# A change to a kernel

A Trainium2 kernel in raw Bass. Each change is traced through the code before it is run; then its result is given, and at the end why.

## The inputs

From the reference program:

~~~python
D_MODEL = 1024
BATCH = 1
SEQ = 256
DEPTH = 2
N_MIXERS = 3
N_HEADS = 8
HEAD_DIM = D_MODEL // N_HEADS
ROT_DIM = HEAD_DIM // 4
ROPE_THETA = 500000.0
MOBA_BLOCK = 256
MOBA_TOPK = 3
Q_CHUNK = 16
POOL_WINDOWS = (2, 4, 8, 16)
N_POOL_GROUPS = len(POOL_WINDOWS)
POOL_GROUP_DIM = D_MODEL // N_POOL_GROUPS
CONV_WIDTH = 3
D_FF = 4 * D_MODEL
NORM_EPS = 1e-6
NEG_INF = -1e30
CHUNK = 64
N_A_LAYERS = DEPTH // 2
N_B_LAYERS = DEPTH - N_A_LAYERS
MLA_HEADS = 8
Q_LORA = 384
KV_LORA = 256
NOPE_DIM = 128
ROPE_DIM = 64
V_DIM = 128
ROPE_THETA_2 = 10000.0
Q_BLOCK = 128
B_HEADS = 16
B_HEAD_DIM = 64
LEFT_CHUNKS = 8
BAND = (LEFT_CHUNKS + 1) * CHUNK
MAX_REL = 256
REL_TABLE = MAX_REL + CHUNK
D_FF_2 = -(-8 * D_MODEL // (3 * 256)) * 256
EPS = 1e-6
_drawn_inputs = setup_inputs
def setup_inputs(seed=0):
    out = dict(first_inputs(seed))
    for name, value in second_inputs(seed + 1).items():
        if name != "x":
            out[name + "_2"] = value
    return out
def setup_inputs(seed=0):
    import zlib
    import numpy as np
    out = dict(_drawn_inputs(seed))
    spreads = {}
    factors = {'norm_mix': 4.478, 'mla_g_q_2': 4.225, 'b_rel_table_2': 3.767}
    for name, (base, spread) in spreads.items():
        noise = np.random.default_rng([zlib.crc32(name.encode()), seed]).standard_normal(out[name].shape)
        drawn = base * np.exp(spread * noise) if base else spread * noise
        out[name] = __import__('jax').numpy.asarray(drawn.astype(out[name].dtype))
    for name, factor in factors.items():
        out[name] = (out[name] * factor).astype(out[name].dtype)
    return out
~~~

## The kernel

This version passes the check below. Parts that the changes do not touch are left out, as marked.

~~~python
from contextlib import ExitStack
import concourse.bass as bass
from concourse import mybir
F32 = mybir.dt.float32
F32R = mybir.dt.float32r
I32 = mybir.dt.int32
ALU = mybir.AluOpType
ACT = mybir.ActivationFunctionType
P = 128
T = 256
TT = T // P
D = 1024
# ... lines 13 to 15 left out
W = 2048
SLOTS = 4
HALF = 512
# ... lines 19 to 32 left out
C_IDENT = 0
# ... lines 34 to 42 left out
        first = len(CHUNKS)
# ... lines 44 to 46 left out
        first = len(CHUNKS)
# ... lines 48 to 54 left out
        first = len(CHUNKS)
# ... lines 56 to 83 left out
def place():
    ffn = {AT["ffn0"] + m for m in range(2, 3 * NF)} | {AT["ffn1"] + m for m in range(2, 3 * NF)}
    slot, prev, nth = [], [], []
    last = [-SLOTS + s for s in range(SLOTS)]
    count = [0] * SLOTS
# ... lines 89 to 96 left out
SLOT, PREV, NTH = place()
def due(cursor, w_o, h):
    return h >= 3 and PREV[cursor] < w_o + max(0, (h - 4) // 2)
ROWS = ["mix0", "mlp0", "mix1", "pool_scale", "mlp1", "final", "pre0", "lora", "post0", "fpre0",
        "fpost0", "kvsrc", "pre1", "post1", "fpre1", "fpost1"]
ROW = {name: i for i, name in enumerate(ROWS)}
ROW_SLOTS = 3
NORMS = ["mix0", "mlp0", "mix1", "mlp1", "final", "pre0", "lora", "post0", "fpre0", "fpost0",
         "kvsrc", "post1", "fpre1", "fpost1"]
NORM = {name: i for i, name in enumerate(NORMS)}
def two_blocks(nc, a, out):
    with ExitStack() as ctx:
        def sb(name, shape, dt=F32):
            return ctx.enter_context(nc.sbuf_tensor(name, shape, dt))
        def sem(name):
            return ctx.enter_context(nc.semaphore(name))
        raw = sb("raw", [P, SLOTS, W])
        whi = sb("whi", [P, SLOTS, W], F32R)
        wlo = sb("wlo", [P, SLOTS, W], F32R)
        x = sb("x", [P, TT, D])
        xs = sb("xs", [P, TT, D])
        junk = sb("junk", [P, D])
        act_hi = sb("act_hi", [P, KT, T], F32R)
        act_lo = sb("act_lo", [P, KT, T], F32R)
        rows = sb("rows", [P, ROW_SLOTS, D])
# ... lines 122 to 137 left out
        scale_row = sb("scale_row", [P, T])
# ... lines 139 to 154 left out
        V = xs
        V2 = arena[:, 2048:4096].rearrange("p (t n) -> p t n", t=TT)
        ident = const[:, C_IDENT:C_IDENT + P]
# ... lines 158 to 160 left out
        ps = ctx.enter_context(nc.psum_tensor("ps", [P, 8 * HALF], F32))
        def bank(b, lo=0, hi=HALF):
            return ps[:, b * HALF + lo:b * HALF + hi]
        w_loaded = [sem(f"w_loaded{s}") for s in range(SLOTS)]
        hi_ready = sem("hi_ready")
        lo_ready = sem("lo_ready")
        w_used = sem("w_used")
        row_loaded = [sem(f"row_loaded{s}") for s in range(ROW_SLOTS)]
        first_row_loaded = sem("first_row_loaded")
        first_half_loaded = sem("first_half_loaded")
        first_half_hi = sem("first_half_hi")
# ... lines 172 to 177 stand in the diff
        bias_loaded = [sem(f"bias_loaded{s}") for s in range(8)]
        bias_free = sem("bias_free")
        bias_edge = sem("bias_edge")
        bias_ready = sem("bias_ready")
        out_stored = sem("out_stored")
        chain = sem("chain")
        angle_ready = sem("angle_ready")
        trig_ready = sem("trig_ready")
        x_ready = sem("x_ready")
# ... lines 187 to 189 left out
        xs_ready = sem("xs_ready")
# ... lines 191 to 244 left out
        XR = {"mix0": 0, "mlp0": 1, "mix1": 2, "mlp1": 3, "final": 4, "pre0": 5, "fpre0": 6,
              "kvsrc": 7, "pre1": 7, "fpre1": 8}
        TURN = {"mix0": 0, "mlp0": 1, "mlp1": 2, "pre0": 3, "lora": 4, "fpre0": 5, "kvsrc": 6,
                "pre1": 7, "fpre1": 8}
        XSR = {"mix0": 0, "mlp0": 1, "mix1": 2, "mlp1": 3, "pre0": 4, "lora": 5, "fpre0": 6,
               "kvsrc": 7, "pre1": 8, "fpre1": 9}
        ACTN = {"mix0": 0, "mlp0": 1, "mix1": 2, "mlp1": 3, "pre0": 4, "lora": 5, "fpre0": 6,
                "kvsrc": 7, "pre1": 8, "fpre1": 9}
        ACC = {"wo": 0, "mlp0": 1, "mlp1": 2, "mwo": 3, "ffn0": 4, "bwo": 5, "ffn1": 6}
# ... lines 254 to 260 stand in the diff
            h, t = (p % 2, p // 2) if name in BY_TILES else (p // 2, p % 2)
            return h, t, slice(h * HALF, (h + 1) * HALF)
        def act_quarter(acts, name, p):
            h, t, _ = quarter(name, p)
            return acts[:, 4 * h:4 * h + 4, t * P:(t + 1) * P]
        def by_token(ap):
            return ap.rearrange("p (f t) -> p f t", t=T)
        scales_2 = scale_row[:, :].unsqueeze(1).broadcast_to([P, 2, T])
        def lora_acc(t, lo, hi):
            at = (2 * t + 1) * HALF - 352
# ... lines 271 to 275 left out
        w_qkv = a["attn_w_qkv"][0].rearrange("(h k p) (n f) -> h n p k f", h=2, p=P, f=HALF)
# ... lines 277 to 283 left out
        def source(kind, i):
            if kind == "qkv":
                return w_qkv[i % 2, QKV_ORDER[i // 2]]
            if kind == "wo":
                return two_rows(a["attn_w_o"][0])[i]
            if kind == "pool":
                return a["pool_w"][0].rearrange("g (k p) f -> p (g k) f", p=P)
            if kind == "wa":
                return two_rows(a["mla_w_a_2"][0])[i]
            if kind == "uqr":
                return a["mla_w_uq_2"][0].rearrange("(k p) (h d) -> p k h d", p=P, d=192)[:, :, :, 128:192]
            if kind == "uq":
                return a["mla_w_uq_2"][0].rearrange("(k p) (h d) -> p k h d", p=P, d=192)[:, :, 4 * i:4 * i + 4, 0:128]
            if kind == "ukv":
                return a["mla_w_ukv_2"][0].rearrange("(k p) (n f) -> n p k f", p=P, f=1024)[i]
            if kind == "mwo":
                return two_rows(a["mla_w_o_2"][0])[i]
            if kind == "kvk":
                return a["w_kv_shared_2"].rearrange("(k p) (n f) -> n p k f", p=P, f=FC)[i]
            if kind == "kvv":
                return a["w_kv_shared_2"].rearrange("(h k p) (n f) -> h n p k f", h=2, p=P, f=HALF)[i % 2, 2 + i // 2]
            if kind == "bq":
                return a["b_w_q_2"][0].rearrange("(k p) (n f) -> n p k f", p=P, f=FC)[i]
            if kind == "bwo":
                return two_rows(a["b_w_o_2"][0])[i]
            return {"up": w_up1, "down": w_down1, "gate2": w_gate2, "up2": w_up2,
                    "down2": w_down2}[kind][i[0], i[1]]
        row_source = {
            "mix0": a["norm_mix"][0:1, :], "mlp0": a["norm_mlp"][0:1, :], "mix1": a["norm_mix"][1:2, :],
# ... lines 313 to 315 left out
            "fpre0": a["ffn_pre_g_2"][0:1, :], "fpost0": a["ffn_post_g_2"][0:1, :],
            "kvsrc": a["kv_src_g_2"].rearrange("(a n) -> a n", a=1),
            "pre1": a["attn_pre_g_2"][1:2, :], "post1": a["attn_post_g_2"][1:2, :],
            "fpre1": a["ffn_pre_g_2"][1:2, :], "fpost1": a["ffn_post_g_2"][1:2, :],
# ... lines 320 to 322 left out
        for r, name in enumerate(ROWS):
            seen[r % ROW_SLOTS] += 0 if name == "mix0" else 32 if name == "lora" else 16
            ROW_LANDED[name] = seen[r % ROW_SLOTS]
        def row(name, lo=0, hi=D):
            return rows[:, ROW[name] % ROW_SLOTS, lo:hi]
        def wait_row(eng, name):
            if name == "mix0":
                eng.wait_ge(first_row_loaded, 16)
# ... lines 331 to 333 left out
        def _(sp):
            def load(c, s, src, width, freed):
                if freed is not None:
                    sp.wait_ge(lo_ready, freed)
                sp.dma_start(raw[:, s, 0:width].rearrange("p (k f) -> p k f", f=src.shape[-1]), src)\
                  .then_inc(w_loaded[s], 16)
            def load_one(c):
                kind, i, width = CHUNKS[c]
                if kind in ("uq", "uqr"):
                    s, n = SLOT[c], QL // P
                    sp.wait_ge(lo_ready, PREV[c] + 1)
                    src = source(kind, i)
                    dst = raw[:, s, 0:width].rearrange("p (k h d) -> p k h d", k=n, d=src.shape[-1])
                    for k in range(n):
                        sp.dma_start(dst[:, k], src[:, k]).then_inc(w_loaded[s], 16)
# ... lines 349 to 360 stand in the diff
                    sp.dma_start(const[:, C_CAUSAL:NCONST], a["const"][:, C_CAUSAL:NCONST])\
                      .then_inc(masks_loaded, 16)
            for layer in range(2):
                n0 = AT[f"mlp{layer}"]
                for m in range(3):
                    load_one(n0 + m)
                with sp.Fori(0, (NM - 2) // 2) as i:
                    for j in range(4):
                        c = n0 + 3 + j
                        src = w_up1[layer, i * 2 + 2 + j // 2] if j % 2 == 0 else w_down1[layer, i * 2 + 1 + j // 2]
                        sp.wait_ge(lo_ready, i * 4 + (c - 3))
                        sp.dma_start(raw[:, SLOT[c], :].rearrange("p (k f) -> p k f", f=src.shape[-1]), src)\
                          .then_inc(w_loaded[SLOT[c]], 16)
                load_one(n0 + 31)
                if layer == 0:
                    load_one(AT["pool"])
            for c in range(AT["wa"], AT["ffn0"]):
                load_one(c)
            for layer in range(2):
                n0 = AT[f"ffn{layer}"]
                for m in range(4):
                    load_one(n0 + m)
                with sp.Fori(1, NF - 1) as i:
                    for j, src in enumerate((w_down2[layer, i - 1], w_gate2[layer, i + 1], w_up2[layer, i + 1])):
                        c = n0 + 4 + j
                        sp.wait_ge(lo_ready, i * 3 + (c - 3 + 1 - 3))
                        sp.dma_start(raw[:, SLOT[c], :].rearrange("p (k f) -> p k f", f=src.shape[-1]), src)\
                          .then_inc(w_loaded[SLOT[c]], 16)
                load_one(n0 + 31)
                load_one(n0 + 32)
                if layer == 0:
                    for c in range(AT["kvk"], AT["ffn1"]):
                        load_one(c)
            for t in range(TT):
                for h in range(2):
                    sp.wait_ge(x_ready, 4 * 9 + 2 * t + h + 1)
                    cols = slice(h * HALF, (h + 1) * HALF)
                    sp.dma_start(out[0, t * P:(t + 1) * P, cols], x[:, t, cols]).then_inc(out_stored, 16)
            sp.wait_ge(out_stored, 16 * 2 * TT)
# ... lines 400 to 405 left out
        BOTH = "both token tiles"
# ... lines 407 to 417 left out
        def _(pool):
            def load_row(name):
# ... lines 420 to 423 left out
                if name == "lora":
                    pool.dma_start(rows[:, s, 0:QL], a["mla_g_q_2"][0:1, :].partition_broadcast(P)
                                 .rearrange("q a n -> q (a n)")).then_inc(row_loaded[s], 16)
                    pool.dma_start(rows[:, s, QL:QL + KVL], a["mla_g_kv_2"][0:1, :].partition_broadcast(P)
                                 .rearrange("q a n -> q (a n)")).then_inc(row_loaded[s], 16)
                else:
                    pool.dma_start(rows[:, s, :], row_source[name].partition_broadcast(P)
# ... lines 431 to 444 left out
            pool.wait_ge(hi_ready, 2)
# ... lines 446 to 460 left out
        def post_stats(act, sum_squares, root, name, done, acc):
# ... lines 462 to 464 left out
            act.wait_ge(w_used, done)
            sum_squares(name, 1, ps[:, D:2 * D], D)
            root(name, 1)
        def copy_heads(act, i):
            n = QKV_ORDER[i]
            dst = qT if n < 2 else kT
            for b in range(2):
                act.wait_ge(heads_turned, 2 * i + b + 1)
                h = 4 * (n % 2) + 2 * b
                nc.scalar.activation(dst[:, h:h + 2, :].rearrange("p h t -> p (h t)"),
                                     bank(4 + 2 * (i % 2) + b), ACT.Copy).then_inc(heads_copied, 1)
# ... lines 476 to 480 left out
        def _(act):
            cursor = [0]
# ... lines 483 to 487 left out
            def hi_part(s, width, loaded, freed):
                act.wait_ge(w_loaded[s], loaded)
                if freed is not None:
                    act.wait_ge(w_used, freed)
                nc.scalar.activation(whi[:, s, 0:width], raw[:, s, 0:width], ACT.Copy).then_inc(hi_ready, 1)
# ... lines 493 to 496 left out
            def hi_half():
                q = cursor[0]
                s, n = SLOT[q], half_done[0]
                if n == 0:
                    act.wait_ge(w_loaded[s], 16 * NTH[q])
# ... lines 502 to 504 left out
                if n:
                    ins.then_inc(hi_ready, 1)
# ... lines 507 to 517 left out
            def root(name, t, width=1):
                count = 2 if t is BOTH else 1
                act.wait_ge(var_ready, 2 * NORM[name] + (2 if t is BOTH else t + 1))
                nc.scalar.activation(norm_stat(name, t, 2, 0, width), norm_stat(name, t, 1, 0, width),
                                     ACT.Sqrt).then_inc(root_ready, count)
            def stats(name):
                for t in range(TT):
                    act.wait_ge(x_ready, x_done(name, t))
# ... lines 526 to 529 left out
            def copy_turned(name, parts=range(4)):
                for p in parts:
                    act.wait_ge(turned, 4 * TURN[name] + p + 1)
                    nc.scalar.activation(act_quarter(act_hi, name, p), bank(4 + p).rearrange("p (k t) -> p k t", t=P),
                                         ACT.Copy).then_inc(act_hi_ready, 1)
# ... lines 535 to 548 left out
            def copy_out(at, k):
                act.wait_ge(at.mixed, k + 1)
                nc.scalar.activation(act_hi[:, k, :], bank(7, 0, T), ACT.Copy).then_inc(at.o_hi, 1)
            def attention(at, w_o, fill):
                for h in range(at.heads + 3):
# ... lines 554 to 564 left out
                    if due(cursor[0], w_o, h):
# ... lines 566 to 576 left out
            def mlp_layer(f, layer):
# ... lines 578 to 583 left out
                def tail(i, first, last=False):
# ... lines 585 to 587 left out
                    nc.scalar.activation((last_hhi if last else hhi)[:, :, :].rearrange("p k t -> p (k t)"), hf, ACT.Copy)\
# ... lines 589 to 592 left out
                extra = cursor[0] - (n0 + 3)
                with act.Fori(0, (NM - 2) // 2) as n:
                    for u in range(2):
                        i = n * 2 + 1 + u
                        head(i, False)
                        for m in (3 + 2 * u + extra, 4 + 2 * u + extra):
                            c = n0 + m
                            hi_part(SLOT[c], W, n * 16 + 16 * NTH[c], n * 4 + (c - 3))
                        tail(i, False)
                cursor[0] = n0 + 31 + extra
                assert cursor[0] == n0 + 32
# ... lines 604 to 606 left out
            def ffn_layer(f):
# ... lines 608 to 613 left out
                def tail(i, first, last=False):
# ... lines 615 to 617 left out
                    nc.scalar.activation((last_hhi if last else hhi)[:, :, :].rearrange("p k t -> p (k t)"), hf, ACT.Copy)\
                        .then_inc(f.hi_done, 1)
                def part(c, n):
                    hi_part(SLOT[c], W, n * 16 + 16 * (NTH[c] - 1), n * 3 + (c - 2 - 3))
                hi_before(n0 + 1)
                assert cursor[0] == n0 + 4, (cursor[0], n0)
# ... lines 624 to 626 left out
                    part(n0 + 4, i)
                    head(i, False)
                    part(n0 + 5, i)
                    part(n0 + 6, i)
                    tail(i, False)
                cursor[0] = n0 + 31
                hi_next()
                hi_next()
                head(NF - 1, False)
# ... lines 636 to 650 stand in the diff
            nc.scalar.activation(sin[:, :, :], red[:, :, :], ACT.Sin).then_inc(trig_ready, 1)
            act.wait_ge(angle_ready, 2)
            nc.scalar.activation(cos[:, :, :], red2[:, :, :], ACT.Sin).then_inc(trig_ready, 1)
            act.wait_ge(scale_ready, 2)
            def copy_qkv(i):
                n = QKV_ORDER[i]
                hi_before(2 * i + 1)
                act.wait_ge(w_used, 2 * i + 2)
                dst = qk_tok[:, 0, n * HALF:(n + 1) * HALF] if n < 4 else V[:, 0, (n - 4) * HALF:(n - 3) * HALF]
                nc.scalar.activation(dst, bank(2 * (i % 2)), ACT.Copy, scale=norm_stat("mix0", 0, 6))\
# ... lines 661 to 673 left out
            copy_turned("mlp0")
# ... lines 675 to 678 left out
            for b in range(4):
                act.wait_ge(pooled, b + 1)
                nc.scalar.activation(act_hi[:, 2 * b:2 * b + 2, :].rearrange("p k t -> p (k t)"), bank(4 + b),
                                     ACT.Copy).then_inc(act_hi_ready, 1)
            hi_before(AT["pool"])
            copy_turned("mlp1")
# ... lines 685 to 687 left out
            copy_turned("pre0", (0, 1))
            hi_before(AT["wa"])
            stats("final")
            copy_turned("pre0", (2,))
            for t in range(TT):
                act.wait_ge(x_ready, x_done("pre0", t))
                act.wait_ge(squares, squares_after("pre0", t) - 1)
                sum_squares("pre0", t, x[:, t, :], D)
                if t == 0:
                    copy_turned("pre0", (3,))
# ... lines 698 to 703 left out
            def copy_lora(p):
# ... lines 705 to 708 left out
                nc.scalar.activation(act_hi[:, k0:k0 + n, t * P:(t + 1) * P],
                                     bank(b, 0, n * P).rearrange("p (k t) -> p k t", t=P), ACT.Copy)\
                    .then_inc(act_hi_ready, 1)
                if k1 == 6:
                    nc.scalar.activation(krT[:, t * P:(t + 1) * P], bank(b, n * P, (n + 1) * P), ACT.Copy)\
                        .then_inc(kr_copied, 1)
            def copy_q(j):
                act.wait_ge(w_used, AT["uq"] + j + 1)
                for b in range(2):
                    h = 4 * j + 2 * b
                    nc.scalar.activation(qT[:, h:h + 2, :].rearrange("p h t -> p (h t)"), bank((2, 4)[j] + b),
                                         ACT.Copy).then_inc(qn_copied, 1)
            def copy_keys(j):
                act.wait_ge(k_done, j + 1)
                for b in range(2):
                    nc.scalar.activation(kT[:, 4 * j + 2 * b:4 * j + 2 * b + 2, :].rearrange("p h t -> p (h t)"),
                                         bank((2, 0)[j] + b), ACT.Copy).then_inc(kn_copied, 1)
# ... lines 726 to 768 left out
            act.wait_ge(diagonal_ready, 2 * SPREAD["kvsrc"] + 2)
            for n in range(2):
# ... lines 771 to 773 left out
                nc.scalar.activation(V2[:, 0, n * HALF:(n + 1) * HALF], bank(2 * n), ACT.Copy,
                                     scale=norm_stat("kvsrc", 0, 6)).then_inc(vs_copied, 1)
# ... lines 776 to 791 left out
        def _(dve):
            cursor = [0]
# ... lines 794 to 798 left out
            def lo_part(s, width, value):
                dve.wait_ge(hi_ready, value)
                nc.vector.tensor_tensor(wlo[:, s, 0:width], raw[:, s, 0:width], whi[:, s, 0:width].bitcast(F32),
                                        ALU.subtract).then_inc(lo_ready, 1)
# ... lines 803 to 806 left out
            def lo_half():
                q = cursor[0]
                s, n = SLOT[q], half_done[0]
                dve.wait_ge(hi_ready, q + 1)
                cols = slice(n * D, (n + 1) * D)
# ... lines 812 to 814 left out
                if n:
                    ins.then_inc(lo_ready, 1)
# ... lines 817 to 855 left out
            def norm(name):
                inverse_root(name, BOTH)
                wait_row(dve, name)
                for p in range(4):
                    h, t, cols = quarter(name, p)
                    scaled(xs[:, t, cols], x[:, t, cols], name, t, row(name)[:, cols]).then_inc(xs_ready, 1)
                dve.wait_ge(xs_ready, 4 * XSR[name] + 4)
# ... lines 863 to 874 left out
            def late_roots(name, square=False):
# ... lines 876 to 879 left out
                else:
                    dve.sem_inc(scale_ready, 2)
            def gained(name, p):
                h, t, cols = quarter(name, p)
                if p == 0:
                    wait_row(dve, name)
                level = TAKEN_AT.get(name, name)
                dve.wait_ge(x_ready, 4 * XR[level] + p + 1 if name in BY_QUARTERS + BY_TILES else x_done(name, t))
                nc.vector.tensor_tensor(xs[:, t, cols], x[:, t, cols], row(name)[:, cols], ALU.mult)\
                    .then_inc(xs_ready, 1)
                if p == 3:
                    dve.wait_ge(xs_ready, 4 * XSR[name] + 4)
                    if name not in TAKEN_AT:
                        release_row()
            def release_row():
                dve.sem_inc(row_used, 1)
            def split_turned(name, parts=range(4)):
                for p in parts:
                    dve.wait_ge(act_hi_ready, 4 * ACTN[name] + p + 1)
                    nc.vector.tensor_tensor(act_quarter(act_lo, name, p), bank(4 + p).rearrange("p (k t) -> p k t", t=P),
                                            act_quarter(act_hi, name, p).bitcast(F32), ALU.subtract)\
                        .then_inc(act_lo_ready, 1)
            def residual(done, acc, scales=None, then=None):
                for p in range(4):
                    h, t, cols = quarter(then, p)
                    dve.wait_ge(*((acc_part, 3 * acc + p + 1) if p < 3 else (w_used, done)))
# ... lines 906 to 912 left out
                    ins.then_inc(x_ready, 1)
                    if then:
                        gained(then, p)
            def post(name, before=None, then=None):
                wait_row(dve, name)
                for t in range(TT):
# ... lines 919 to 921 left out
                    for h in range(2):
                        cols = slice(h * HALF, (h + 1) * HALF)
                        nc.vector.scalar_tensor_tensor(out=x[:, t, cols], in0=xs[:, t, cols],
                                                       scalar=norm_stat(name, t, 6), in1=x[:, t, cols],
                                                       op0=ALU.mult, op1=ALU.add).then_inc(x_ready, 1)
# ... lines 927 to 961 left out
            def split_out(at, k):
                dve.wait_ge(at.o_hi, k + 1)
                nc.vector.tensor_tensor(act_lo[:, k, :], bank(7, 0, T), act_hi[:, k, :].bitcast(F32),
                                        ALU.subtract).then_inc(at.o_lo, 1)
            def attention(at, masks, w_o, fill):
                for h in range(at.heads + 4):
# ... lines 968 to 978 left out
                    if h and due(cursor[0], w_o, h - 1):
# ... lines 980 to 988 left out
            def hidden_lo(f, i, last=False):
                hi, lo = (last_hhi, last_hlo) if last else (hhi, hlo)
                dve.wait_ge(f.hi_done, i + 1)
                nc.vector.tensor_tensor(lo[:, :, :].rearrange("p k t -> p (k t)"), hf,
                                        hi[:, :, :].rearrange("p k t -> p (k t)").bitcast(F32),
                                        ALU.subtract).then_inc(f.lo_done, 1)
            def mlp_layer(f, between=None):
# ... lines 996 to 1002 left out
                extra = cursor[0] - (n0 + 3)
                square(0, True)
                hidden_lo(f, 0)
                with dve.Fori(0, (NM - 2) // 2) as n:
                    for u in range(2):
                        i = n * 2 + 1 + u
                        square(i)
                        for m in (3 + 2 * u + extra, 4 + 2 * u + extra):
                            lo_part(SLOT[n0 + m], W, n * 4 + (n0 + m + 1))
                        hidden_lo(f, i)
                cursor[0] = n0 + 31 + extra
# ... lines 1014 to 1018 left out
            def ffn_layer(f, name):
# ... lines 1020 to 1038 left out
                with dve.Fori(1, NF - 1) as i:
                    lo_part(SLOT[n0 + 4], W, i * 3 + (n0 + 2))
                    scale_gate(i, i * 3 + n0)
                    lo_part(SLOT[n0 + 5], W, i * 3 + (n0 + 3))
                    gated(i, i * 3 + (n0 + 1))
                    lo_part(SLOT[n0 + 6], W, i * 3 + (n0 + 4))
                    hidden_lo(f, i)
                cursor[0] = n0 + 31
                lo_next()
                lo_next()
                scale_gate(NF - 1, n0 + 3 * (NF - 1))
# ... lines 1050 to 1067 stand in the diff
            link(nc.vector.tensor_copy(pos_f[:, :, :], pos_i[:, :, :]))
            dve.wait_ge(const_loaded, 16)
            for t in range(TT):
                nc.vector.tensor_scalar(ang[:, t, 0:ROT1], inv[:, 0:ROT1], pos_f[:, 0, t:t + 1], None, ALU.mult)
                ins = nc.vector.tensor_scalar(ang[:, t, ROT1:NA], inv[:, ROT1:NA], pos_f[:, 1, t:t + 1], None,
                                              ALU.mult)
            link(ins)
            link(nc.vector.tensor_scalar(turns[:, :, :], ang[:, :, :], INV_2PI, MAGIC, ALU.mult, ALU.add))
            link(nc.vector.tensor_scalar(turns[:, :, :], turns[:, :, :], -MAGIC, None, ALU.add))
            src = ang
            for n, part in enumerate((PI_A, PI_B, PI_C)):
# ... lines 1079 to 1083 left out
            dve.sem_inc(angle_ready, 1)
# ... lines 1085 to 1091 left out
            def copy_qkv(i):
# ... lines 1093 to 1095 left out
                dst = qk_tok[:, 1, n * HALF:(n + 1) * HALF] if n < 4 else V[:, 1, (n - 4) * HALF:(n - 3) * HALF]
                nc.vector.tensor_scalar(dst, bank(2 * (i % 2) + 1), norm_stat("mix0", 1, 6), None, ALU.mult)\
                    .then_inc(qkv_v, 1)
                if n < 4:
                    dve.wait_ge(qkv_v, i + 1)
                    dve.wait_ge(qkv_a, i + 1)
                    v4 = qk_tok[:, :, n * HALF:(n + 1) * HALF].rearrange("p t (h d) -> p t h d", d=HD1)
# ... lines 1103 to 1117 left out
            split_turned("mlp0")
# ... lines 1119 to 1123 left out
            for b in range(4):
                dve.wait_ge(act_hi_ready, 4 * ACTN["mix1"] + b + 1)
                nc.vector.tensor_tensor(act_lo[:, 2 * b:2 * b + 2, :].rearrange("p k t -> p (k t)"), bank(4 + b),
                                        act_hi[:, 2 * b:2 * b + 2, :].rearrange("p k t -> p (k t)").bitcast(F32),
                                        ALU.subtract).then_inc(act_lo_ready, 1)
            lo_before(AT["pool"])
            wait_row(dve, "pool_scale")
            for p in range(4):
                h, t, cols = quarter("mlp1", p)
                dve.wait_ge(*((pool_part, p + 1) if p < 3 else (w_used, AT["pool"] + 1)))
                link(nc.vector.tensor_tensor(xs[:, t, cols], bank(2 * t + h), row("pool_scale")[:, cols], ALU.mult))
                nc.vector.tensor_tensor(x[:, t, cols], x[:, t, cols], xs[:, t, cols], ALU.add).then_inc(x_ready, 1)
                gained("mlp1", p)
            release_row()
            split_turned("mlp1")
# ... lines 1139 to 1149 left out
            for p in range(4):
                h, t, cols = quarter("pre0", p)
                nc.vector.tensor_tensor(x[:, t, cols], x[:, t, cols], row("final")[:, cols], ALU.mult)\
                    .then_inc(x_ready, 1)
# ... lines 1154 to 1160 left out
            dve.wait_ge(x_ready, 4 * XR["pre0"] + 4)
            dve.sem_inc(row_used, 2)
            lo_before(AT["wa"] + 2)
            def lora_gained(t):
                nc.vector.tensor_tensor(xs[:, t, 0:QL + KVL], lora_acc(t, 0, QL + KVL), row("lora", 0, QL + KVL),
                                        ALU.mult).then_inc(xs_ready, 1)
# ... lines 1167 to 1190 left out
            dve.wait_ge(xs_ready, 4 * XSR["lora"] + 2)
# ... lines 1192 to 1222 left out
            for t in range(TT):
# ... lines 1224 to 1229 left out
                dve.sem_inc(xs_ready, 1)
# ... lines 1231 to 1246 left out
            dve.sem_inc(qr_roped, 1)
            def copy_values(j):
                dve.wait_ge(w_used, AT["ukv"] + j + 1)
                nc.vector.tensor_copy(V[:, 1, j * HALF:(j + 1) * HALF], bank((1, 3)[j])).then_inc(v_copied, 1)
# ... lines 1251 to 1264 left out
            split_turned("fpre0")
            diagonals("fpre0")
            ffn_layer(ffn[0], "fpre0")
            lo_before(ffn[0].first + 32)
            post("fpost0", "fpre0", "kvsrc")
            split_turned("kvsrc")
            diagonals("kvsrc")
            dve.wait_ge(turned, 4 * TURN["kvsrc"] + 4)
            for p in range(4):
                gained("pre1", p)
            copy_scales("kvsrc")
# ... lines 1276 to 1280 left out
            for n in range(2):
# ... lines 1282 to 1284 left out
                nc.vector.tensor_scalar(V2[:, 1, n * HALF:(n + 1) * HALF], bank(2 * n + 1),
                                        norm_stat("kvsrc", 1, 6), None, ALU.mult).then_inc(v_copied, 1)
            split_turned("pre1")
# ... lines 1288 to 1310 left out
            post("post1", None, "fpre1")
            split_turned("fpre1")
            diagonals("fpre1")
            ffn_layer(ffn[1], "fpre1")
            post("fpost1", "fpre1")
        @block.tensor
        def _(pe):
            def wait_chunk(value):
                pe.wait_ge(lo_ready, value)
            def product(dst, left, right, start, stop, **kw):
                nc.tensor.matmul(dst, lhsT=left[0], rhs=right[0], start=start, stop=False, **kw)
                nc.tensor.matmul(dst, lhsT=left[0], rhs=right[1], start=False, stop=False, **kw)
                return nc.tensor.matmul(dst, lhsT=left[1], rhs=right[0], start=False, stop=stop, **kw)
            def slot(c):
                s = SLOT[c]
                return (whi[:, s, :], wlo[:, s, :])
            def cols(w, lo, hi):
                return (w[0][:, lo:hi], w[1][:, lo:hi])
            def acts(k, lo=0, hi=T):
                return (act_hi[:, k, lo:hi], act_lo[:, k, lo:hi])
            BUSY = {"mlp1": (2, 3, 3, 2, 1), "pre0": (4, 1, 0, 0, 0), "mlp0": (0, 1, 1, 0, 1),
                    "fpre0": (4, 1, 6, 1, 2), "kvsrc": (8, 1, 6, 1, 2),
                    "fpre1": (4, 1, 6, 1, 2),
                    moba: (0, 0, 0, 0), mla: (0, 0, 0, 0)}
            def keep_busy(n, b):
                for _ in range(n):
# ... lines 1337 to 1348 stand in the diff
                    k0, k1 = blocks[h]
                    for k in range(k0, k1):
                        ins = nc.tensor.transpose(bank(4 + p, (k - k0) * P, (k - k0 + 1) * P),
                                                  xs[:, t, k * P:(k + 1) * P], ident)
                    ins.then_inc(turned, 1)
                if name in BUSY and 3 in parts:
                    keep_busy(BUSY[name][4], 0)
            def turn_lora(p):
                t, k0, k1 = LORA_PARTS[p]
                pe.wait_ge(xs_ready, 4 * XSR["lora"] + p + 1)
                for k in range(k0, k1):
                    ins = nc.tensor.transpose(bank(LORA_BANKS[p], (k - k0) * P, (k - k0 + 1) * P),
                                              xs[:, t, k * P:(k + 1) * P], ident)
                ins.then_inc(turned, 1)
            def wait_acts(name, count=4):
                pe.wait_ge(act_lo_ready, 4 * ACTN[name] + count)
            QUARTERS = [(h, t) for h in range(2) for t in range(TT)]
            TILES = [(h, t) for t in range(TT) for h in range(2)]
            def rows_out(w, k0, left, first, last, final=None, rows_of=(0, 1)):
                for n, (half, t) in enumerate(final or TILES):
                    for k in rows_of:
                        ins = product(bank(2 * t + half), left(k0 + k, t),
                                      cols(w, k * D + half * HALF, k * D + (half + 1) * HALF),
# ... lines 1372 to 1376 left out
            def tiles_out(w, b, enter=None, columns=(0, 1)):
                for f in columns:
                    for k in range(KT):
                        if enter and f == 0 and k % 4 == 0:
                            wait_acts(enter, 3 + k // 4 if enter in BY_TILES else 2 + 2 * (k // 4))
                        ins = product(bank(b, f * T, (f + 1) * T),
                                      cols(w, k * FC + f * P, k * FC + (f + 1) * P), acts(k),
# ... lines 1384 to 1392 left out
            def head_out(first, k, final, tiles=range(TT)):
# ... lines 1394 to 1396 left out
                if k == KT - 1:
                    rows_out(slot(c), k - 1, lambda k, t: acts(k, t * P, (t + 1) * P), False, True, final, (1,))\
                        .then_inc(w_used, 1)
                else:
                    at = (k % 2) * D
                    for t in tiles:
                        for half in range(2):
                            ins = product(bank(2 * t + half), acts(k, t * P, (t + 1) * P),
                                          cols(slot(c), at + half * HALF, at + (half + 1) * HALF),
# ... lines 1406 to 1408 left out
            def turn_probs(at, g, buffer):
# ... lines 1410 to 1412 left out
                for b in range(3):
                    ins = nc.tensor.transpose(bank(6, b * P, (b + 1) * P),
                                              probs[:, buffer, b * P:(b + 1) * P], ident)
# ... lines 1416 to 1456 left out
            def pair_values(at, value, j):
# ... lines 1458 to 1460 left out
                for b in range(2):
                    for e in range(2):
                        o = ps[64 * e:64 * (e + 1), 7 * HALF + b * P:7 * HALF + T]
# ... lines 1464 to 1480 left out
            def mlp_layer(f, norm):
                n0 = f.first
                def up(c, i, value, first=False, second=False):
# ... lines 1484 to 1486 left out
                    tiles_out(slot(c), 5 if first else 4, norm if first else None).then_inc(w_used, 1)
                def down(c, i, value, first=False, last=False):
# ... lines 1489 to 1491 left out
                    rows_out(slot(c), 0, lambda k, t: (hi[:, k, t * P:(t + 1) * P], lo[:, k, t * P:(t + 1) * P]),
# ... lines 1493 to 1502 left out
            def ffn_layer(f, norm):
                n0 = f.first
                def gate_up(c, i, value, first=False):
# ... lines 1506 to 1508 left out
                    tiles_out(slot(c), 4, norm if first else None).then_inc(w_used, 1)
# ... lines 1510 to 1514 left out
                    tiles_out(slot(c + 1), 5).then_inc(w_used, 1)
                def down(c, i, value, first=False, last=False):
                    wait_chunk(value)
                    pe.wait_ge(f.lo_done, i + 1)
                    hi, lo = (last_hhi, last_hlo) if last else (hhi, hlo)
                    rows_out(slot(c), 0, lambda k, t: (hi[:, k, t * P:(t + 1) * P], lo[:, k, t * P:(t + 1) * P]),
                             first, last, TILES if last else None).then_inc(w_used, 1)
                gate_up(n0, 0, n0 + 1, True)
                gate_up(n0 + 2, 1, n0 + 3)
                down(n0 + 4, 0, n0 + 5, first=True)
                with pe.Fori(2, NF) as i:
# ... lines 1526 to 1550 stand in the diff
                                      cols(slot(c), k * HALF, (k + 1) * HALF),
                                      start=kh == 0 and k == 0, stop=kh == 1 and k == 3)
                ins.then_inc(w_used, 1)
            def turn_heads(i):
                n = QKV_ORDER[i]
                pe.wait_ge(roped, i + 1)
                if i == 0:
                    wait_acts("mix0")
                if i >= 2:
                    pe.wait_ge(heads_copied, 2 * (i - 1))
                for b in range(2):
                    for h in range(2):
                        for t in range(TT):
                            col = n * HALF + (2 * b + h) * HD1
                            ins = nc.tensor.transpose(
                                bank(4 + 2 * (i % 2) + b, h * T + t * P, h * T + (t + 1) * P),
                                qk_tok[:, t, col:col + HD1], ident)
# ... lines 1568 to 1583 left out
            def keys(t):
                return slice(0, (t + 1) * P)
# ... lines 1586 to 1589 left out
            turn("mlp0")
# ... lines 1591 to 1593 left out
            for kk in range(KT):
                if kk % 4 == 0:
                    pe.wait_ge(xs_ready, 4 * XSR["mix1"] + 2 + 2 * (kk // 4))
# ... lines 1597 to 1599 left out
                nc.tensor.matmul(o, lhsT=xs[:, 0, kk * P:(kk + 1) * P], rhs=const[:, band:band + T],
                                 start=True, stop=False)
                ins = nc.tensor.matmul(o[:, P:T], lhsT=xs[:, 1, kk * P:(kk + 1) * P],
# ... lines 1603 to 1607 left out
            for n, (h, t) in enumerate(QUARTERS):
                wait_acts("mix1", 2 * h + 2)
                for g in (2 * h, 2 * h + 1):
                    for k in range(2):
                        ins = product(bank(2 * t + h, (g % 2) * FC, (g % 2 + 1) * FC),
                                      acts(2 * g + k, t * P, (t + 1) * P),
                                      cols(slot(c), (2 * g + k) * FC, (2 * g + k + 1) * FC),
                                      start=k == 0, stop=k == 1)
                ins.then_inc(pool_part if n < 3 else w_used, 1)
            turn("mlp1")
            mlp_layer(mlp[1], "mlp1")
            turn("pre0", parts=(0, 1))
# ... lines 1620 to 1718 left out
            for j in range(4):
# ... lines 1720 to 1723 left out
                tiles_out(slot(c), 4 + j % 2, "kvsrc" if j == 0 else None).then_inc(w_used, 1)
# ... lines 1725 to 1746 left out
            for j in range(4):
                c = AT["bq"] + j
                wait_chunk(c + 1)
                if j < 2:
                    tiles_out(slot(c), 4 + j, "pre1" if j == 0 else None).then_inc(w_used, 1)
# ... lines 1752 to 1758 left out
                tiles_out(slot(c), 3 - j, columns=(1,)).then_inc(w_used, 1)
# ... lines 1760 to 1807 left out
~~~

## The check

Each version is built for the chip and then run in the instruction-level simulator with its race detector on. The run must end, and the outputs must be finite and agree with the reference within bounds. A version can fail by a data race, a semaphore race, a deadlock, NaN or inf, wrong values, a read of memory that it has not written, or a refusal by the build. The simulator fills memory that was never written with NaN and refuses most reads of bytes that still belong to an earlier tile.

## Change 1, to the kernel above

~~~diff
--- before.py
+++ after.py
@@ -172,6 +172,12 @@
         first_half_lo = sem("first_half_lo")
         row_used = sem("row_used")
         x_loaded = sem("x_loaded")
+        x_rest_loaded = sem("x_rest_loaded")
+        second_half_loaded = sem("second_half_loaded")
+        second_half_hi = sem("second_half_hi")
+        second_half_lo = sem("second_half_lo")
+        ones_made = sem("ones_made")
+        first_row_spread = sem("first_row_spread")
         const_loaded = sem("const_loaded")
         masks_loaded = sem("masks_loaded")
         pos_loaded = sem("pos_loaded")
@@ -254,7 +260,7 @@
         BY_QUARTERS = ("mlp0", "mix1", "mlp1", "final", "pre0")
         def x_done(name, t):
             return 4 * XR[name] + (3 + t if name in BY_QUARTERS else 2 * (t + 1))
-        BY_TILES = ("fpre0", "kvsrc", "pre1", "fpre1")
+        BY_TILES = ("mix0", "fpre0", "kvsrc", "pre1", "fpre1")
         TAKEN_AT = {"pre0": "final"}
         SPREAD = {"fpre0": 0, "kvsrc": 1, "fpre1": 2}
         def quarter(name, p):
@@ -349,12 +355,16 @@
                     return
                 load(c, SLOT[c], source(kind, i), width, PREV[c] + 1 if PREV[c] >= 0 else None)
             sp.dma_start(const[:, 0:C_CAUSAL], a["const"][:, 0:C_CAUSAL]).then_inc(const_loaded, 16)
-            sp.dma_start(x[:, :, :], a["x"][0].rearrange("(t p) n -> p t n", p=P)).then_inc(x_loaded, 16)
-            first = source("qkv", 0)
-            for h, landed in enumerate((first_half_loaded, w_loaded[SLOT[0]])):
-                sp.dma_start(raw[:, SLOT[0], h * D:(h + 1) * D].rearrange("p (k f) -> p k f", f=HALF),
-                             first[:, 2 * h:2 * h + 2]).then_inc(landed, 16)
-            load_one(1)
+            x_rows = a["x"][0].rearrange("(t p) n -> p t n", p=P)
+            def load_half(c, h, landed):
+                sp.dma_start(raw[:, SLOT[c], h * D:(h + 1) * D].rearrange("p (k f) -> p k f", f=HALF),
+                             source("qkv", c)[:, 2 * h:2 * h + 2]).then_inc(landed, 16)
+            sp.dma_start(x[:, 0, :], x_rows[:, 0, :]).then_inc(x_loaded, 16)
+            load_half(0, 0, first_half_loaded)
+            sp.dma_start(x[:, 1, :], x_rows[:, 1, :]).then_inc(x_rest_loaded, 16)
+            load_half(0, 1, w_loaded[SLOT[0]])
+            load_half(1, 0, second_half_loaded)
+            load_half(1, 1, w_loaded[SLOT[1]])
             for c in range(2, AT["mlp0"]):
                 load_one(c)
                 if c == 5:
@@ -636,15 +646,19 @@
                 tail(NF - 1, False, True)
                 preload(ACT.Sqrt)
                 hi_before(n0 + 3 * (NF - 1) + 1)
-            act.dma_start(rows[:, 0, :], row_source["mix0"].partition_broadcast(P)
-                          .rearrange("q a n -> q (a n)")).then_inc(first_row_loaded, 16)
-            copy_turned("mix0", (0, 1))
-            for h, landed in enumerate((first_half_loaded, w_loaded[SLOT[0]])):
+            act.dma_start(rows[0:1, 0, :], row_source["mix0"].rearrange("a n -> a n")).then_inc(first_row_loaded, 16)
+            def hi_part_of(c, h, landed, done):
                 act.wait_ge(landed, 16)
-                nc.scalar.activation(whi[:, SLOT[0], h * D:(h + 1) * D], raw[:, SLOT[0], h * D:(h + 1) * D],
-                                     ACT.Copy).then_inc(hi_ready if h else first_half_hi, 1)
-            cursor[0] = 1
-            copy_turned("mix0", (2, 3))
+                nc.scalar.activation(whi[:, SLOT[c], h * D:(h + 1) * D], raw[:, SLOT[c], h * D:(h + 1) * D],
+                                     ACT.Copy).then_inc(done, 1)
+            copy_turned("mix0", (0,))
+            hi_part_of(0, 0, first_half_loaded, first_half_hi)
+            copy_turned("mix0", (1, 2))
+            hi_part_of(0, 1, w_loaded[SLOT[0]], hi_ready)
+            copy_turned("mix0", (3,))
+            hi_part_of(1, 0, second_half_loaded, second_half_hi)
+            hi_part_of(1, 1, w_loaded[SLOT[1]], hi_ready)
+            cursor[0] = 2
             hi_before(0)
             stats("mix0")
             act.wait_ge(angle_ready, 1)
@@ -1050,18 +1064,34 @@
                 gated(NF - 1, n0 + 3 * (NF - 1) + 1)
                 hidden_lo(f, NF - 1, True)
                 lo_before(n0 + 3 * (NF - 1) + 1)
+            nc.vector.memset(scale_row[0:1, 0:P], 1.0).then_inc(ones_made, 1)
+            def first_gained(p):
+                h, t, cols = quarter("mix0", p)
+                nc.vector.tensor_tensor(xs[:, t, cols], x[:, t, cols], bank(2 + h), ALU.mult).then_inc(xs_ready, 1)
+            def lo_part_of(c, h, made, count, done):
+                cols = slice(h * D, (h + 1) * D)
+                dve.wait_ge(made, count)
+                nc.vector.tensor_tensor(wlo[:, SLOT[c], cols], raw[:, SLOT[c], cols],
+                                        whi[:, SLOT[c], cols].bitcast(F32), ALU.subtract).then_inc(done, 1)
+            dve.wait_ge(first_row_spread, 1)
             dve.wait_ge(x_loaded, 16)
-            dve.sem_inc(x_ready, 4)
-            for p in range(4):
-                gained("mix0", p)
-            split_turned("mix0", (0, 1))
-            for h, done in enumerate((first_half_lo, lo_ready)):
-                dve.wait_ge(hi_ready if h else first_half_hi, 1)
-                cols = slice(h * D, (h + 1) * D)
-                nc.vector.tensor_tensor(wlo[:, SLOT[0], cols], raw[:, SLOT[0], cols],
-                                        whi[:, SLOT[0], cols].bitcast(F32), ALU.subtract).then_inc(done, 1)
-            cursor[0] = 1
-            split_turned("mix0", (2, 3))
+            dve.sem_inc(x_ready, 2)
+            first_gained(0)
+            first_gained(1)
+            split_turned("mix0", (0,))
+            dve.wait_ge(x_rest_loaded, 16)
+            dve.sem_inc(x_ready, 2)
+            first_gained(2)
+            lo_part_of(0, 0, first_half_hi, 1, first_half_lo)
+            split_turned("mix0", (1, 2))
+            lo_part_of(0, 1, hi_ready, 1, lo_ready)
+            first_gained(3)
+            dve.wait_ge(xs_ready, 4 * XSR["mix0"] + 4)
+            release_row()
+            lo_part_of(1, 0, second_half_hi, 1, second_half_lo)
+            split_turned("mix0", (3,))
+            lo_part_of(1, 1, hi_ready, 2, lo_ready)
+            cursor[0] = 2
             lo_before(0)
             late_roots("mix0")
             dve.wait_ge(pos_loaded, 32)
@@ -1337,12 +1367,19 @@
                     nc.tensor.matmul(bank(b, 0, T), lhsT=ident, rhs=const[:, C_BAND:C_BAND + T],
                                      start=True, stop=True)
             def turn(name, blocks=((0, 4), (4, 8)), parts=range(4)):
-                if name == "mix0":
+                if name == "mix0" and 0 in parts:
+                    pe.wait_ge(ones_made, 1)
+                    pe.wait_ge(first_row_loaded, 16)
+                    for h in range(2):
+                        ins = nc.tensor.matmul(bank(2 + h), lhsT=scale_row[0:1, 0:P],
+                                               rhs=rows[0:1, 0, h * HALF:(h + 1) * HALF], start=True, stop=True)
+                    ins.then_inc(first_row_spread, 1)
                     pe.wait_ge(const_loaded, 16)
-                    for _ in range(8):
-                        nc.tensor.matmul(bank(7, 0, P), lhsT=ident, rhs=ident, start=True, stop=True)
                 for p in parts:
                     h, t, _ = quarter(name, p)
+                    if name == "mix0":
+                        for _ in range((3, 0, 3, 0)[p]):
+                            nc.tensor.matmul(bank(7, 0, P), lhsT=ident, rhs=ident, start=True, stop=True)
                     if name in BUSY:
                         keep_busy(BUSY[name][p], 7)
                     pe.wait_ge(xs_ready, 4 * XSR[name] + p + 1)
@@ -1526,25 +1563,28 @@
                     gate_up(n0 + 5, i, i * 3 + (n0 + 6 - 6))
                     down(n0 + 7, i - 1, i * 3 + (n0 + 8 - 6))
                 down(n0 + 32, NF - 1, n0 + 33, last=True)
-            turn("mix0")
+            turn("mix0", parts=(0, 1, 2))
             def qkv_products(i, kh):
                 c = 2 * i + kh
-                if c == 0:
-                    wait_acts("mix0", 2)
+                if c < 2:
+                    half_lo = (first_half_lo, second_half_lo)[c]
                     for h in range(2):
-                        pe.wait_ge(*((lo_ready, 1) if h else (first_half_lo, 1)))
+                        pe.wait_ge(*((lo_ready, c + 1) if h else (half_lo, 1)))
                         for t in range(TT):
+                            if h == 0:
+                                wait_acts("mix0", c + 1 + 2 * t)
                             for k in range(2 * h, 2 * h + 2):
-                                ins = product(bank(t), acts(k, t * P, (t + 1) * P),
-                                              cols(slot(c), k * HALF, (k + 1) * HALF), start=k == 0, stop=False)
+                                ins = product(bank(t), acts(4 * c + k, t * P, (t + 1) * P),
+                                              cols(slot(c), k * HALF, (k + 1) * HALF),
+                                              start=c == 0 and k == 0, stop=c == 1 and k == 3)
+                            if c == 0 and h == 1 and t == 0:
+                                turn("mix0", parts=(3,))
                     ins.then_inc(w_used, 1)
                     return
                 wait_chunk(c + 1)
                 if i >= 2 and kh == 0:
                     pe.wait_ge(qkv_a, i - 1)
                     pe.wait_ge(qkv_v, i - 1)
-                if i == 0:
-                    wait_acts("mix0", 2 * kh + 2)
                 for t in range(TT):
                     for k in range(4):
                         ins = product(bank(2 * (i % 2) + t), acts(4 * kh + k, t * P, (t + 1) * P),
~~~

### Trace

1. The hunks in order.
 - Semaphores: six new ones (`x_rest_loaded`, `second_half_loaded`, `second_half_hi`, `second_half_lo`, `ones_made`, `first_row_spread`).
 - `BY_TILES` gains `"mix0"`, which alters `quarter`.
 - SP: x and chunks 0 and 1 load in halves.
 - ACT: the mix0 row goes to partition 0 of `rows` slot 0; chunks 0 and 1 are rounded in halves.
 - DVE: ones go into `scale_row[0:1, 0:P]`; `first_gained` reads banks 2 and 3; the lo halves are reordered.
 - PE `turn`: two K=1 matmuls into banks 2 and 3; warm-up matmuls into bank 7.
 - PE `qkv_products`: chunks 0 and 1 are done by halves and token tiles, with turn part 3 nested inside.

2. Quarter order. With mix0 in `BY_TILES`, `h, t = p % 2, p // 2` gives p0=(0,0), p1=(1,0), p2=(0,1), p3=(1,1). `act_quarter`, `turn`, `copy_turned`, `split_turned` and `first_gained` all take it from `quarter`, so producers and consumers agree. `x_done("mix0", t)` stays 2(t+1), that is 2 and 4.

3. x loads. `x_loaded` covers x[:,0], and DVE waits 16 before `dve.sem_inc(x_ready, 2)` and quarters 0 and 1. `x_rest_loaded` covers x[:,1], waited before the second increment and quarters 2 and 3. Could ACT's `stats` read tile 1 early? It waits `x_ready` 4 for t=1, which only the second increment supplies. Each DMA has its own semaphore, so no partial counts mix. That matters because the Trainium skill's DMA page warns that a semaphore shared by two transfers in flight can reach its value before the first has landed.

4. Weight loads. Chunk 0's halves use `first_half_loaded` and `w_loaded[SLOT[0]]`; chunk 1's use `second_half_loaded` and `w_loaded[SLOT[1]]`. Each chunk still adds 16 to its slot's `w_loaded`, so later `16 * NTH` waits hold. `source("qkv", 1)` is [128, 4, 512]; `[:, 2h:2h+2]` is 1024 columns, matching `h * D:(h + 1) * D`. Chunks 0 and 1 are first occupants of their slots, so no freeing wait is lost.

5. Row slot 0. Only partition 0 is now written: `rows[0:1, 0, :]` from a [1,1024] source. Does anything read the other 127 partitions under mix0? The printed reader was `gained("mix0", p)`, now removed; `first_gained` takes `bank(2 + h)` instead. PE reads `rows[0:1, 0, ...]` after `first_row_loaded` 16. The slot is released after DVE waits `xs_ready` 4, which follows `first_row_spread` and so follows the PE read. The next write of the slot is therefore ordered. The release count remains one.

6. The spread matmul. lhsT is `scale_row[0:1, 0:P]`, [1,128]; rhs is [1,512]; the output is [128,512] fp32, one bank, which the Trainium skill's PSUM page permits. The ones come from DVE's memset, waited through `ones_made`. Each output is 1.0 times the gain, from a single term. `start=True` overwrites, so stale PSUM does not enter. The increment sits on the second matmul; the TensorE page of the Trainium skill says matmuls complete in program order, so bank 2 is ready too. `first_gained` has one PSUM input and one SBUF input, legal for VectorE.

7. Does PE reuse banks 2 and 3 while DVE still reads them? Group i=0 uses banks 0 and 1. Group i=1 uses 2 and 3, beginning with c=2 at `wait_chunk(3)`. `lo_ready` 3 comes after DVE's `lo_part_of(1, 1, ...)`, itself after `first_gained(3)` and the wait on `xs_ready` 4. The reads are finished, and bank collision is excluded.

8. Bank 7. Warm-ups run three before p0 and three before p2; part 3's transposes write the same bank later on the same PE queue. ACT reads bank 7 only after `turned` 4. The warm-ups use `ident` after `const_loaded` 16. The nested call with `parts=(3,)` skips the one-time block and runs zero warm-ups, so it does not add to `first_row_spread` or write banks 2 and 3 again.

9. Is there a cycle among ACT, DVE and PE?
 - DVE makes ones, PE spreads, DVE gives `xs_ready` 1 and 2. PE turns p0, ACT copies it, DVE splits it (`act_lo_ready` 1).
 - DVE gives `xs_ready` 3, so PE can turn p1 and p2. ACT's first half gives `first_half_hi`; DVE gives `first_half_lo`.
 - ACT copies p1 and p2; DVE splits to `act_lo_ready` 3. ACT gives `hi_ready` 1; DVE gives `lo_ready` 1, then `xs_ready` 4.
 - PE in c=0, h=0 needs acts 1 and 3; h=1 needs `lo_ready` 1. After t=0 it turns part 3 on `xs_ready` 4. All are available without part 3.
 - ACT copies p3 and makes chunk 1's first hi half. DVE gives `second_half_lo`, splits p3 (4), then waits `hi_ready` 2 and gives `lo_ready` 2.
 - PE in c=1 needs `second_half_lo`, acts 2 and 4, then `lo_ready` 2. Every wait is met.

10. Product indices. For c=0, t=0 the wait is 1 (p0, h=0), and for t=1 it is 3 (p2). For c=1 they are 2 (p1) and 4 (p3). `acts(4 * c + k)` reads k-tiles 0 to 3 then 4 to 7, the quarters just waited on; ACT and DVE write other quarters at disjoint k or token ranges. `start` is true only at c=0, k=0 for each bank t; `stop` only at c=1, k=3. Part 3's transposes clear bits in bank 7 alone, so the open sums in banks 0 and 1 survive. `ins` is local, ending on t=1, and gives one `w_used` per chunk.

11. Counters and aliases. `hi_ready` and `lo_ready` reach 2, matching `cursor[0] = 2` on both engines. First halves use private semaphores; DVE's `hi_ready` waits have ACT as sole incrementer. `V = xs` is overwritten later: ACT has waited `turned` 4, and DVE `act_hi_ready` 4, so the transposes have read xs. The later writers of `scale_row` are partly in left-out lines; DVE's copies after the spread are already behind `first_row_spread`. The total semaphore count is in left-out lines too; six are added against the 256 on the core, of which some are reserved.

12. The forecast is a pass. The riskiest new access is DVE's read of banks 2 and 3 for the gain while PE runs ahead; `wait_chunk(3)` closes it, because DVE raises `lo_ready` to 3 only after `first_gained(3)`. The remaining doubt lies in unprinted readers of mix0's row or of x.

Verdict before the run: it passes the check (chance of passing: 88 in 100).

### Result

The version passed the check. It also gave the right result on a Trainium2 chip.

## Why change 1 passed

A near version failed with a data race:

~~~text
PsumBankConflict: PSUM bank conflict (core 0): PE WRITE(ps) and the earlier DVE READ(ps) both use PSUM bank 3, partitions 0-31, and nothing orders them: the earlier instruction is DVE instruction #10 and engine PE is only synchronized with DVE instructions through #8.
Prior Instruction I-1426 : DVE TensorTensor out=[dt.float32@xs_set+1536:[[2048, 128], [1, 512]]] in=[dt.float32@x_set+1536:[[2048, 128], [1, 512]], dt.float32@ps_set+1536:[[4096, 128], [1, 512]]] op=AluOpType.mult  update:S[xs_ready]++1
[cut]
~~~

From that version to this one:

~~~diff
--- before.py
+++ after.py
@@ -1368,5 +1368,5 @@
                                      start=True, stop=True)
             def turn(name, blocks=((0, 4), (4, 8)), parts=range(4)):
-                if name == "mix0":
+                if name == "mix0" and 0 in parts:
                     pe.wait_ge(ones_made, 1)
                     pe.wait_ge(first_row_loaded, 16)
@@ -1578,6 +1578,6 @@
                                               cols(slot(c), k * HALF, (k + 1) * HALF),
                                               start=c == 0 and k == 0, stop=c == 1 and k == 3)
-                        if c == 0 and h == 0:
-                            turn("mix0", parts=(3,))
+                            if c == 0 and h == 1 and t == 0:
+                                turn("mix0", parts=(3,))
                     ins.then_inc(w_used, 1)
                     return
~~~

The weak spot is the call `turn("mix0", parts=(3,))` nested inside `qkv_products`. The block at the head of `turn` writes the spread gains into banks 2 and 3, and DVE's `first_gained` reads those banks until `first_gained(3)`. The guard `if name == "mix0" and 0 in parts:` keeps that block to the first call.

The near version tests only `name == "mix0"`, so the nested call repeats both matmuls. Its message fits exactly. The read is at `ps_set+1536`, bank 3, with `x_set+1536`: token tile 1, half 1, so `first_gained(3)`.

Counting DVE's compute instructions from the memset, #8 is the split of quarter 2, #9 is `lo_part_of(0, 1, ...)` and #10 is `first_gained(3)`. PE has `wait_acts` value 3, which reaches #8. The wait on `xs_ready` 4 stands after the repeated block, too late for it.

Moving the call to `h == 1 and t == 0` adds `lo_ready` 1, which reaches only #9, so by the code the move alone would leave the race; not run. The rule comes from the message, and the Trainium skill's PSUM page agrees: two engines must not access one bank and quadrant at once. After the guard, the next PE write of banks 2 and 3 is group i=1, behind `wait_chunk(3)`.

The trace in hindsight. The forecast was right. Step 8 decided it: "The nested call with `parts=(3,)` skips the one-time block" is exactly what the near version lacked. Step 12 ranked a different crossing of banks 2 and 3 as the riskiest, the later qkv group, and closed that one soundly with `wait_chunk(3)`. Step 4's first occupancy of the slots, step 5's next row load and step 11's later writers of `scale_row` rest partly on left-out lines. The simulator pass settles the doubt over unprinted readers of mix0's row and of x for the check; the separate chip run gave the right result.

To carry over. When a helper that also does one-time PSUM setup is split into several calls, check that the setup cannot repeat in a later call while another engine still reads those banks; a wait placed after the setup inside the helper does not protect it.
